# A change to a kernel

A Trainium2 kernel in Tile. Each change is traced through the code before it is run; then its result is given, and at the end why.

## The inputs

From the reference program:

~~~python
D_MODEL = 1024
BATCH = 1
SEQ = 512
DEPTH = 2
N_MIXERS = 2
EXPAND = 2
D_INNER = EXPAND * D_MODEL
HEAD_SIZE = 64
N_HEADS = D_INNER // HEAD_SIZE
LORA_DECAY = 64
LORA_A = 64
LORA_V = 32
N_LERP = 6
CONV_WIDTH = 3
N_RWKV = (DEPTH + 1) // 2
N_CONV = DEPTH // 2
RMS_EPS = 1e-6
GN_EPS = 64e-5
L2_EPS = 1e-12
DEPTH_2 = 1
CHUNK = 64
CONV_DIM = D_MODEL // 2
CONV_WIDTH_2 = 31
N_HEADS_2 = 8
HEAD_DIM = 64
ATT_DIM = N_HEADS_2 * HEAD_DIM
QBLOCK = 128
D_FF = ((8 * D_MODEL + 3 * 256 - 1) // (3 * 256)) * 256
EPS = 1e-6
IN_COLS = 2 * CONV_DIM + 3 * ATT_DIM + 2 * D_MODEL
_drawn_inputs = setup_inputs
def setup_inputs(seed=0):
    out = dict(first_inputs(seed))
    for name, value in second_inputs(seed + 1).items():
        if name != "x":
            out[name + "_2"] = value
    return out
def setup_inputs(seed=0):
    import zlib
    import numpy as np
    out = dict(_drawn_inputs(seed))
    spreads = {}
    factors = {'a_w1': 3.381,
     'a_w2': 3.38,
     'a_lnw': 3.843,
     'a_lnb': 3.817,
     'conv_ln_b_2': 5.103,
     'b_conv_branch_2': 2.964,
     'b_norm': 3.903}
    for name, (base, spread) in spreads.items():
        noise = np.random.default_rng([zlib.crc32(name.encode()), seed]).standard_normal(out[name].shape)
        drawn = base * np.exp(spread * noise) if base else spread * noise
        out[name] = __import__('jax').numpy.asarray(drawn.astype(out[name].dtype))
    for name, factor in factors.items():
        out[name] = (out[name] * factor).astype(out[name].dtype)
    return out
~~~

## The kernel

This version passes the check below. Parts that the changes do not touch are left out, as marked.

~~~python
from contextlib import ExitStack
from functools import partial
import concourse.bass as bass
import concourse.tile as tile
from concourse import mybir
from concourse._compat import with_exitstack
F32 = mybir.dt.float32
F32R = mybir.dt.float32r
I32 = mybir.dt.int32
AF = mybir.ActivationFunctionType
ALU = mybir.AluOpType
AX = mybir.AxisListType
PSUM = bass.MemoryType.PSUM
DRAM = bass.MemoryType.DRAM
P = 128
T = 512
NT = T // P
# ... lines 18 to 21 left out
C = 64
NC = T // C
# ... lines 24 to 30 left out
class Products:
# ... lines 32 to 34 left out
    def bank(self, name="b"):
# ... lines 36 to 72 left out
    def feat_group(self, ws, x, late=()):
        nc = self.nc
        xh, xl = x
        late = list(late)
# ... lines 77 to 87 left out
    def dense_tok(self, pss, src, x, nk, done, tail=1, ahead=(), prep=None):
# ... lines 89 to 92 left out
        def mm(w, c, k, t):
            wh, wl = w
            kk = 2 * c + k
            s, e = kk == 0, kk == nk - 1
            th, tl = (z[kk][:, t * P:(t + 1) * P] for z in (xh, xl))
            nc.tensor.matmul(pss[t], th, wh[:, k, :], start=s, stop=False)
            nc.tensor.matmul(pss[t], th, wl[:, k, :], start=False, stop=False)
            nc.tensor.matmul(pss[t], tl, wh[:, k, :], start=False, stop=e)
# ... lines 101 to 125 left out
def two_block_kernel(ctx, tc, A, out):
# ... lines 127 to 133 left out
    wraw = ctx.enter_context(tc.tile_pool(name="wraw", bufs=2))
    whl = ctx.enter_context(tc.tile_pool(name="whl", bufs=2))
    small = ctx.enter_context(tc.tile_pool(name="small", bufs=2))
    dram = ctx.enter_context(tc.tile_pool(name="dram", bufs=1, space=DRAM))
    rc = ctx.enter_context(tc.tile_pool(name="rc", bufs=1))
# ... lines 139 to 168 left out
    ident = ctile([P, P], "ident")
# ... lines 170 to 211 left out
    with ExitStack() as rk_ctx:
# ... lines 213 to 232 left out
        kz = rk_ctx.enter_context(tc.tile_pool(name="kz", bufs=1))
        for name, shape in (("sums", [P, KI // 2, 2, NC, 2]), ("pcl", [P, KI // 2, 2, NC])):
            sconst[name] = kz.tile(shape, F32, tag=name, name=name)
        iv = rk_ctx.enter_context(tc.tile_pool(name="iv", bufs=1))
# ... lines 237 to 241 left out
def pre_phase(nc, tc, A, E):
    pack, col, cols, slot, power, hid = (E[k] for k in ("pack", "col", "cols", "slot", "power", "hid"))
    wraw, whl, small, ident, ones, x_v = (E[k] for k in ("wraw", "whl", "small", "ident", "ones", "x_v"))
# ... lines 245 to 251 left out
    with ExitStack() as s:
        hp = s.enter_context(tc.tile_pool(name="hp", bufs=1))
# ... lines 254 to 309 left out
        def start():
            wv = value_weights(0)
            F, H, W, X, B, r = {}, {}, {}, {}, {}, {}
# ... lines 313 to 318 left out
            def mm(t, c, passes):
                for k in range(2):
                    for p in passes:
                        a, b = ((0, 0), (1, 0), (0, 1))[p]
                        kk = 2 * c + k
                        w = H[c].rearrange("p (k f) -> p k f", k=2) if b == 0 else W[c][1]
                        nc.tensor.matmul(pss[t], xv[a][:, kk, t * P:(t + 1) * P], w[:, k, :],
                                         start=(kk, p) == (0, 0), stop=(kk, p) == (KD - 1, 2))
# ... lines 327 to 399 left out
        class Hidden:
# ... lines 401 to 412 left out
            def end(self):
# ... lines 414 to 433 left out
        pack("pkB", ["b_conv_branch_2", "conv_dw_b_2", "conv_ln_g_2", "conv_ln_b_2", "a_lnw", "a_lnb"], hp, ps8, ahead["sp"])
        pack("pkC", ["conv_dw_w_2"], hp, ps8, ahead["sp"])
        for k in range(KD):
            xj = hp.tile([P, T], F32, tag="xj", name="xgj", bufs=3)
            lerp(xj, 5, k)
            nc.sync.dma_start(out=xgD[:, k, :], in_=xj)
        gmask = kt([P, 6 * C], "gmask")
# ... lines 441 to 449 left out
        reset = sconst["reset"] = ht([P, NC, C + 1], "reset")
# ... lines 451 to 461 left out
        for i, (key, m, a) in enumerate((("a_w0", 0.5, None), ("a_a0", 0.5, None), ("a_ka", 0.5, None),
# ... lines 463 to 466 left out
        turned = hp.tile([P, 8, 32], F32, tag="xj", name="turned", bufs=3)
        for b in range(0, P, 32):
            src = ident[b:b + 32, b:b + 32].rearrange("p (c u g) -> p c u g", u=1, g=4)
# ... lines 470 to 483 left out
class Ops(list):
    def op(self, eng, cost, fn, pri, key, deps=(), use=(), new=(), dma=0.0, mode=None):
        self.append(dict(eng=eng, cost=cost, fn=fn, pri=pri, key=key, deps=deps, use=use, new=new, dma=dma, mode=mode,
                         j=key[0]))
def emit_ops(nc, tc, ops, bufs):
    ET = mybir.EngineType
    order = list_schedule(ops, bufs)
    with tc.manual_schedule(engines={ET.PE, ET.DVE, ET.Activation, ET.Pool, ET.SP}):
        for o in order:
            o["fn"]()
INVERSE = dict(Nq=2, dn=1, X32=1, xtmp=1, Xd=1, X64=2, XT=1, FT=1)
def inverse(nc, E, L, q, pm, deps=()):
    iv, nD, shared = E["iv"], E["nD"], E["shared"]
    rmask, xone = (E["sconst"][k] for k in ("rmask", "xone"))
    S = shared[q] = {}
    op, pri = L.op, 20 if q == 0 else q - 0.5
    def K(*a):
        return (q,) + a
# ... lines 502 to 505 left out
    def ld_n():
        S["N"] = iv.tile([P, 2, 2, NT, C], F32, tag="Nq", name="Nq", bufs=2)
# ... lines 508 to 511 left out
        def go():
            N = S["N"].rearrange("p j hd cp c -> p (j hd cp) c")[64 * h + 32:64 * h + 64]
            nc.scalar.copy(out=N[:, :, 0:32], in_=N[:, :, 32:64])
        return go
    def dn(p):
        def go():
            if p == 0:
                S["dn"] = iv.tile([P, 2, 32, 32], F32, tag="dn", name="dn")
            src = S["N"][:, p].rearrange("p hd cp c -> p c (hd cp)")[:, 0:32, :]
            nc.vector.transpose(out=S["dn"][:, p].rearrange("p i (u g) -> p i u g", g=4),
                                in_=src.rearrange("p c (u o) -> p c u o", o=1).to_broadcast([P, 32, 8, 4]))
# ... lines 523 to 531 left out
        def go():
            if i == 31:
                S["xtmp"] = iv.tile([P, 2, 80], F32, tag="xtmp", name="xtmp")
            w, c = 8 - i // 4, i // 4
            nc.vector.tensor_tensor(out=tmp(i),
                                    in0=S["dn"][:, :, i:i + 1, 0:i].to_broadcast([P, 2, w, i]),
                                    in1=S["X32"][:, :, c:, i:i + 1].to_broadcast([P, 2, w, i]), op=ALU.mult)
        return go
    def x_sub(i):
        def go():
            X = S["X32"][:, :, i // 4:, 0:i]
            nc.vector.tensor_tensor(out=X, in0=X, in1=tmp(i), op=ALU.subtract)
# ... lines 544 to 546 left out
    for p in range(2):
        op("DVE", 1.15, dn(p), pri + 0.1, K("dn", p), [K("n_diag", 0), K("n_diag", 1)],
# ... lines 549 to 551 left out
    for i in range(31, 0, -1):
        cst = 0.08 + 2 * i * (8 - i // 4) / 960
        op("DVE", cst, x_mul(i), pri + 0.1, K("x_mul", i), prev,
           ["dn", "X32"] + ([] if i == 31 else ["xtmp"]), ["xtmp"] if i == 31 else [])
        op("DVE", cst, x_sub(i), pri + 0.1, K("x_sub", i), [K("x_mul", i)], ["X32", "xtmp"])
        prev = [K("x_sub", i)]
    def xd(p):
        def go():
            if p == 0:
                S["Xd"] = iv.tile([P, 2, 8, 32], F32, tag="Xd", name="Xd")
            nc.vector.transpose(out=S["Xd"][:, p].rearrange("p u (c g) -> p c u g", g=4),
                                in_=S["X32"][:, p].rearrange("p c (u g) -> p c u g", g=4))
        return go
    def place(b):
        def go():
            if b == 0:
                S["X64"] = iv.tile([P, 16, C], F32, tag="X64", name="X64", bufs=2)
                S["X"] = S["X64"].rearrange("p (j hd cp) c -> p j hd cp c", j=2, hd=2)
            nc.scalar.activation(out=S["X64"][:, :, 32 * b:32 * b + 32],
                                 in_=S["Xd"].rearrange("p j u c -> p (j u) c"), func=AF.Copy,
                                 scale=rmask[:, b:b + 1])
        return go
    def xt():
        S["XT"] = iv.tile([P, 16, 32], F32, tag="XT", name="XT")
        nc.vector.transpose(out=S["XT"], in_=S["X64"][:, :, 0:32])
# ... lines 577 to 588 left out
    def h_mm():
        flat = FT.rearrange("p u r -> p (u r)")
        S["ps_h"] = mm16(lambda pa, u: flat[pa, 32 * u:32 * u + 64], S["X64"][:, :, 32:64], "ps_h")
    def h_out(h):
        def go():
            r = slice(64 * h, 64 * h + 32)
            nc.scalar.activation(out=S["X64"][r, :, 32:64], in_=S["ps_h"][r], func=AF.Copy, scale=-1.0)
        return go
    for p in range(2):
        op("DVE", 0.43, xd(p), pri + 0.1, K("xd", p), prev, ["X32"] + (["Xd"] if p else []), [] if p else ["Xd"])
    for b in range(2):
        op("ACT", 0.6, place(b), pri + 0.1, K("place", b), [K("xd", 0), K("xd", 1)],
           ["Xd"] + (["X64"] if b else []), [] if b else ["X64"])
    op("DVE", 0.69, xt, pri + 0.1, K("xt"), [K("place", 0)], ["X64"], ["XT"])
    op("PE", 0.9, ft_mm, pri + 0.1, K("ft_mm"), [K("xt")], ["Nq", "XT"], ["m"], mode="q")
    op("ACT", 0.6, ft, pri + 0.1, K("ft"), [K("ft_mm")], [("m", "ft_mm")], ["FT"])
    op("PE", 0.9, h_mm, pri + 0.1, K("h_mm"), [K("ft"), K("place", 1)], ["FT", "X64"], ["m"], mode="q")
    for h in range(2):
        op("ACT", 0.6, h_out(h), pri + 0.1, K("h_out", h), [K("h_mm")], [("m", "h_mm"), "X64"])
# ... lines 608 to 614 left out
def gate_input(nc, L, E, key, deps, pri):
    rc, xgD, xg = E["rc"], E["xgD"], E["shared"]["xg"]
    def ld_xg(k):
        def go():
            if k == 0:
                xg.append(rc.tile([P, KD, T], F32R, tag="s2", name="xg_hi"))
                xg.append(rc.tile([P, KD, T], F32R, tag="s3", name="xg_lo"))
            nc.sync.dma_start(out=xg[1][:, k, :].bitcast(F32), in_=xgD[:, k, :])
        return go
    def xg_hi(k):
        def go():
            nc.scalar.copy(out=xg[0][:, k, :], in_=xg[1][:, k, :].bitcast(F32))
        return go
    def xg_lo(k):
        def go():
            nc.vector.tensor_tensor(out=xg[1][:, k, :], in0=xg[1][:, k, :].bitcast(F32),
                                    in1=xg[0][:, k, :].bitcast(F32), op=ALU.subtract)
        return go
    for k in range(KD):
        L.op("SP", 0.2, ld_xg(k), pri, (key, "ld_xg", k), deps, dma=1.2)
        L.op("ACT", 0.62, xg_hi(k), pri, (key, "xg_hi", k), [(key, "ld_xg", k)])
        L.op("DVE", 0.69, xg_lo(k), pri, (key, "xg_lo", k), [(key, "xg_hi", k)])
def first_loads(nc, L, E):
    S, kz, iv = E["shared"][0], E["kz"], E["iv"]
    def ld(tag, src, p, bufs):
        def go():
            S[tag, p] = kz.tile([P, 1024], F32, tag=tag, name=tag, bufs=bufs)
            nc.sync.dma_start(out=S[tag, p], in_=src[p])
        return go
    def clear(p):
        def go():
            E["shared"]["VU"].append(iv.tile([P, NC, 2, C], F32, tag=f"VU{p}", name=f"VU{p}"))
            clear_own(nc, E["shared"]["VU"][p], p)
        return go
    def ld_v(p):
        def go():
            v_rows(nc, E["vD"], E["shared"]["VU"][p], p)
# ... lines 652 to 659 left out
def chunk_phase(nc, tc, A, E):
# ... lines 661 to 663 left out
    reset, hind, rkind, half, sums, pcl = (E["sconst"][k] for k in ("reset", "hind", "rkind", "half", "sums", "pcl"))
# ... lines 665 to 667 left out
    with ExitStack() as s:
# ... lines 669 to 676 left out
        def chunks(t):
            return t.rearrange("p (c s) -> p c s", s=C)
        def build(j):
# ... lines 680 to 684 left out
            def K(*a):
                return (j,) + a
# ... lines 687 to 690 left out
            for eng, cost, step, pri, key, deps, use, new in (
                    ("SP", 0.3, "load", j - 1.4, K("ld_l2"), [], [], ["l2r"]),
                    ("ACT", 0.31, "high", j - 0.5, K("l2h"), [K("ld_l2")], ["l2r"], ["l2h"]),
                    ("DVE", 0.33, "low", j - 0.5, K("l2l"), [K("l2h")], ["l2r", "l2h"], ["l2l"])):
# ... lines 695 to 697 left out
                def go():
                    ps = pl.tile([P, T], F32, tag="l", name=f"ps_l{i}")
                    nc.tensor.matmul(ps, S["lh"][:, i, :], x, start=True, stop=False)
                    nc.tensor.matmul(ps, l2lo[:, i, :], x, start=False, stop=True)
                    S[f"l{i}"] = chunks(ps)
                return go
            for i, x in enumerate((hidw, hida)):
                op("PE", 0.46, lora(i, x), j - 0.1 + 0.02 * i, K("lora", i), [K("l2l")], ["l2h", "l2l"], ["l"],
                   mode="w")
            def sg0():
                S["sg"] = st([P, NC, C + 1], "sg")
# ... lines 709 to 716 left out
            op("DVE", 0.35, sg2, j, K("sg2"), [K("sg1")], ["sg"])
# ... lines 718 to 721 left out
            op("DVE", 0.7, sg3, j, K("sg3"), [K("sg2")], ["sg"])
            def dec():
                S["dec"] = st([P, NC, C + 1], "dec")
                nc.scalar.activation(out=S["dec"], in_=S["sg"], func=AF.Exp, scale=-DECAY_C)
            op("ACT", 0.53, dec, j, K("dec"), [K("sg3")], ["sg"], ["dec"])
            def pcl_out():
                nc.scalar.copy(out=pcl[:, q, p, :], in_=S["dec"][:, :, C])
            op("ACT", 0.2, pcl_out, j + 0.6, K("pcl"), [K("dec")], ["dec"])
            def inv():
                S["inv"] = st([P, NC, C], "inv")
                nc.scalar.activation(out=S["inv"], in_=S["sg"][:, :, 1:], func=AF.Exp, scale=DECAY_C)
            op("ACT", 0.52, inv, j, K("inv"), [K("sg3")], ["sg"], ["inv"])
            def tha():
                S["tha"] = st([P, NC, C], "tha")
                nc.scalar.activation(out=S["tha"], in_=S["l1"], func=AF.Tanh, scale=0.5, bias=half[:, 1, j:j + 1])
            op("ACT", 0.57, tha, j, K("tha"), [K("lora", 1)], [("l", "lora", 1)], ["tha"])
            def kmod0():
                S["kmod"] = st([P, NC, C], "kmod")
# ... lines 740 to 743 left out
                def go():
                    raw = S["raw", which] = wraw.tile([P, 1024], F32, tag="wr", name="wr")
                    nc.sync.dma_start(out=raw.rearrange("p (k f) -> p k f", k=KD),
                                      in_=A["a_w_in"][0, which][:, f0:f0 + P].rearrange("(k p) f -> p k f", p=P))
                return go
            def w_hi(which):
                def go():
                    S["wh", which] = whl.tile([P, 1024], F32R, tag="wh", name="wh")
                    nc.scalar.copy(out=S["wh", which], in_=S["raw", which])
                return go
            def w_lo(which, hf):
                def go():
                    if hf == 0:
                        S["wl", which] = whl.tile([P, 1024], F32R, tag="wl", name="wl")
                    sl = slice(T * hf, T * hf + T)
                    nc.vector.tensor_tensor(out=S["wl", which][:, sl], in0=S["raw", which][:, sl],
                                            in1=S["wh", which][:, sl].bitcast(F32), op=ALU.subtract)
# ... lines 761 to 771 left out
            for o, which, x in ((0, 1, xk), (1, 0, xr)):
# ... lines 773 to 776 left out
                def go(f):
                    return (lambda: None) if early else f
# ... lines 779 to 782 left out
                for hf in range(2):
                    op("DVE", 0.0 if early else 0.69, go(w_lo(which, hf)), p0 - 0.25, K("w_lo", which, hf),
# ... lines 785 to 787 left out
                for k in range(KD):
                    n = KD * o + k
                    op("PE", 0.69, dense(which, x, k), p0 + k / 16, K("dense", n),
                       [K("w_lo", which, k // 4), K("lora", 1)] + ([K("dense", n - 1)] if n else []),
                       [("wh", "w_hi", which), ("wl", "w_lo", which, 0)] + ([("k", "dense", KD * o)] if k else []),
                       ["k"] if k == 0 else [], mode="w")
# ... lines 794 to 797 left out
            def kap():
                S["kap"] = st([P, NC, C], "kap")
# ... lines 800 to 803 left out
            op("DVE", 0.69, kmod, j + 0.45, K("kmod"), [K("dense", 7), K("kmod0")], [("k", "dense", 0), "kmod"])
            def ksq():
                S["ksq"] = st([P, NC, C], "ksq")
                nc.scalar.activation(out=S["ksq"], in_=S["kap"], func=AF.Square)
            op("ACT", 0.52, ksq, j + 0.48, K("ksq"), [K("kap")], ["kap"], ["ksq"])
            def kap_p():
                S["kap_p"] = st([P, NC, C], "kap_p")
                nc.vector.scalar_tensor_tensor(out=S["kap_p"], in0=S["tha"], scalar=1.0, in1=S["kap"], op0=ALU.add,
                                               op1=ALU.mult)
            op("DVE", 0.69, kap_p, j + 0.48, K("kap_p"), [K("kap"), K("tha")], ["kap", "tha"], ["kap_p"])
# ... lines 814 to 816 left out
            op("DVE", 0.69, kb_b, j + 0.55, K("kb_b"), [K("kap_p"), K("inv"), K("kb_k")], ["inv", "kap_p", "KB"])
# ... lines 818 to 821 left out
            op("DVE", 0.69, kb_k, j + 0.52, K("kb_k"), [K("kmod"), K("inv")], ["kmod", "inv"], ["KB"])
            def zr_z():
                S["ZR"] = kz.tile([P, 1024], F32, tag="ZR", name="ZR", bufs=4)
                nc.vector.tensor_tensor(out=blocks(S["ZR"], mine), in0=pairs(S["kap"]), in1=pairs(S["dec"][:, :, 0:C]),
                                        op=ALU.mult)
            op("DVE", 0.69, zr_z, j + 0.53, K("zr_z"), [K("kap"), K("dec")], ["kap", "dec"], ["ZR"])
# ... lines 828 to 830 left out
            op("DVE", 0.69, zr_r, j + 0.96, K("zr_r"), [K("dense", 15), K("zr_z")], [("k", "dense", 8), "dec", "ZR"])
            def rkp():
                S["rkp"] = st([P, NC, C], "rkp")
                nc.vector.tensor_tensor(out=S["rkp"], in0=rv(), in1=S["kmod"], op=ALU.mult)
            op("DVE", 0.69, rkp, j + 0.98, K("rkp"), [K("dense", 15), K("kmod")], [("k", "dense", 8), "kmod"], ["rkp"])
            def n_mm():
                ps = S["ps_n"] = pn.tile([P, 2, NC, C], F32, tag="n", name="ps_n")
                kb, zr = (S[n].rearrange("p (c s f) -> p c s f", c=NC, s=2) for n in ("KB", "ZR"))
                for c in range(NC):
# ... lines 840 to 843 left out
            op("PE", 0.45, n_mm, j + 1.3, K("n_mm"), [K("kb_b"), K("zr_z")], ["KB", "ZR"], ["n"], mode="q")
            def n_mask():
                S["N"] = st([P, 2, NT, C], "N")
                nc.vector.tensor_tensor(out=S["N"], in0=S["ps_n"][:, :, 0:NT, :],
                                        in1=gmask[:, 0:C].rearrange("p (a b f) -> p a b f", a=1, b=1)
                                        .to_broadcast([P, 2, NT, C]), op=ALU.mult)
            op("DVE", 0.69, n_mask, j + 1.3, K("n_mask"), [K("n_mm")], ["n"], ["N"])
            def n_scale():
                rt = S["rt"].rearrange("p cp (hd o) -> p hd cp o", o=1).to_broadcast([P, 2, NT, C])
                nc.vector.tensor_tensor(out=S["N"], in0=S["N"], in1=rt, op=ALU.mult)
            op("DVE", 0.69, n_scale, j + 1.4, K("n_scale"), [K("n_mask"), K("sums")], ["N", "rt"])
            def store(src, dst):
                def go():
                    t = S[src]
                    nc.sync.dma_start(out=dst[j], in_=t if src != "N" else t.rearrange("p hd cp f -> p (hd cp f)"))
# ... lines 859 to 862 left out
            def sums_mm():
                ps = S["ps_s"] = pn.tile([P, 2, NC, 2], F32, tag="s", name="ps_s")
                for c in range(NC):
# ... lines 866 to 870 left out
            op("PE", 1.0, sums_mm, j + 1.31, K("sums_mm"), [K("ksq"), K("rkp")], ["ksq", "rkp"], ["s"], mode="h")
# ... lines 872 to 880 left out
            op("DVE", 1.0, sums_out, j + 1.35, K("sums"), [K("sums_mm")], ["s"], ["rt"])
# ... lines 882 to 886 left out
def scan_phase(nc, tc, A, E):
    col, ident, mhalf, vD, xgD, yD, sgD, kbD, zrD, nD, rc, kz, wraw, whl = (
        E[k] for k in ("col", "ident", "mhalf", "vD", "xgD", "yD", "sgD", "kbD", "zrD", "nD", "rc", "kz", "wraw", "whl"))
    gmask, sums, pcl = (E["sconst"][k] for k in ("gmask", "sums", "pcl"))
# ... lines 891 to 893 left out
    with ExitStack() as s:
# ... lines 895 to 897 left out
        pc = s.enter_context(tc.tile_pool(name="pc", bufs=1, space=PSUM))
# ... lines 899 to 901 left out
        Vs = E["shared"]["VU"] + [st([P, NC, 2, C], f"VU{b}") for b in (2, 3)]
# ... lines 903 to 906 left out
        def build(q):
# ... lines 908 to 910 left out
            def K(*a):
                return (q,) + a
            def G(p):
                g = (2 * q + p) % 4
                return gs[g // 2][:, g % 2 * 2048:g % 2 * 2048 + 2048].rearrange("p (hd c s f) -> p hd c s f", hd=2,
                                                                                c=NC, s=2)
            def ld(tag, src, p, bufs):
                def go():
                    S[tag, p] = kz.tile([P, 1024], F32, tag=tag, name=tag, bufs=bufs)
                    nc.sync.dma_start(out=S[tag, p], in_=src[2 * q + p])
                return go
            def chunked(t):
                return t.rearrange("p (c s f) -> p c s f", c=NC, s=2)
            def ld_v(p):
                def go():
                    S["VU", p] = Vs[(2 * q + p) % 4]
                    v_rows(nc, vD, S["VU", p], 2 * q + p)
                return go
            def ld_vn():
                S["V"] = st([P, NC, 2, C], "V")
# ... lines 931 to 933 left out
            if loaded:
                for p in range(2):
                    S["VU", p] = Vs[p]
            for p in range(0 if loaded else 2):
                op("SP", 0.2, ld("KB", kbD, p, 2), q - 1.4, K("ld_kb", p),
                   [] if q == 0 else [(0, "kbt", p, 1)] if q == 1 else [(q - 1, "ld_kb", p)], [], ["KB"], dma=2.5)
                op("SP", 0.2, ld("ZR", zrD, p, 4), q - 1.4, K("ld_zr", p), [K("ld_kb", p)] + ([(0, "zs", NC - 1, y) for y in range(2)] if q == 2 else []), [], ["ZR"], dma=2.5)
                op("SP", 0.4, ld_v(p), q - 1.3, K("ld_v", p), [(0, "clear"), K("ld_zr", p)], [], ["VU"], dma=0.7)
            op("SP", 0.8, ld_vn, q + 1.3, K("ld_vn"), [(q, "u", 0)], [], ["V"], dma=1.4)
            def gram(p, b):
                def go():
                    ps = [pm.tile([P, 4, 2, C], F32, tag="m", name=f"ps_g{hd}") for hd in range(2)]
# ... lines 946 to 953 left out
            def mask(p, b, hd):
                def go():
                    m = gmask[:, 2 * C * p:2 * C * p + 4 * C]
                    nc.vector.tensor_tensor(
                        out=G(p)[:, hd, 4 * b:4 * b + 4, :, :].rearrange("p (a b) s f -> p a (b s f)", b=2),
                        in0=S["gps", p, b][hd].rearrange("p (a b) s f -> p a (b s f)", b=2), in1=over(m, 2),
                        op=ALU.mult)
                return go
            def kbt(p, b):
                def go():
                    ps = S["ps_t", p, b] = pm.tile([P, 4, P], F32, tag="m", name="ps_t")
                    for i in range(4):
                        nc.tensor.transpose(ps[:, i, :], chunked(S["KB", p])[:, 4 * b + i, :, :], ident)
                return go
            def kbt_out(p, b):
                def go():
                    if b == 0:
                        S["KBT", p] = st([P, NC, P], "KBT", 4)
                    nc.scalar.copy(out=S["KBT", p][:, 4 * b:4 * b + 4, :], in_=S["ps_t", p, b])
                return go
            for p in range(2):
                for b in range(2):
                    op("PE", 0.9, gram(p, b), q + 0.01 * (2 * p + b), K("gram", p, b),
                       [], [] if loaded else [("KB", "ld_kb", p), ("ZR", "ld_zr", p)],
                       ["m", "m"] + ([] if b else ["G"]), mode="q")
                    for hd in range(2):
                        op("DVE", 0.69, mask(p, b, hd), q + 0.01 * (2 * p + b), K("mask", p, b, hd),
                           [K("gram", p, b)], [("m", "gram", p, b), ("G", "gram", p, 0)])
            for p in range(2):
                for b in range(2):
                    op("PE", 0.44, kbt(p, b), q + 0.5, K("kbt", p, b), [K("gram", p, 1)], [] if loaded else [("KB", "ld_kb", p)],
                       ["m"] + ([] if b else ["KBT"]), mode="w")
                    op("ACT", 0.59, kbt_out(p, b), q + 0.5, K("KBT", p, b), [K("kbt", p, b)],
                       [("m", "kbt", p, b), ("KBT", "kbt", p, 0)])
            def mm(out, lhs, rhs, start=False):
                nc.tensor.matmul(out, lhs, rhs, start=start, stop=True, skip_group_check=True)
            def each(c):
                for hd in range(2):
                    for p in range(2):
                        yield hd, p, HEADS[own(p, c)], HEADS[1 - own(p, c)]
            def wy(pa, hd, c, y):
                return S["WY"][pa, hd, 2 * (c % 4) + y, :]
            def v_mm(c):
                def go():
                    if c % 4 == 0:
                        S["WY"] = pc.tile([P, 2, 8, C], F32, tag="wy", name="wy")
                    for hd, p, u, v in each(c):
                        mm(wy(u, hd, c, 0), G(p)[:, hd, c, own(p, c), :], S["VU", p][:, c, hd, :], c % 4 == 0)
                    for hd, p, u, v in each(c):
                        mm(wy(v, hd, c, 1), G(p)[:, hd, c, 1 - own(p, c), :], S["VU", p][:, c, hd, :])
                return go
            def z_state(c, y):
                def go():
                    for hd, p, u, v in each(c):
                        i, pa = (1 - own(p, c), v) if y else (own(p, c), u)
                        mm(wy(pa, hd, c, y), chunked(S["ZR", p])[HEADS[hd], c, i, :], S["St", c - 1][HEADS[hd], p, :])
                return go
            def wn(c):
                def go():
# ... lines 1013 to 1033 stand in the diff
                    S["U"] = st([P, 2, C], "UU", 2)
                    rn = sums[:, q, 0, c, :].rearrange("p (hd o) -> p hd o", o=1).to_broadcast([P, 2, C])
                    nc.vector.tensor_tensor(out=S["U"], in0=S["us"][:, 0, 0:2, :], in1=rn, op=ALU.mult)
                return go
            def s_add(c):
                def go():
                    for hd, p, u, v in each(c):
                        mm(S["us"][HEADS[hd], p, 2, :], S["KBT", p][u, c, HEADS[hd]], S["U"][u, hd, :])
                return go
            def s_new(c):
                def go():
                    S["St", c] = st([P, 2, C], "St", 2)
                    nc.vector.tensor_tensor(out=S["St", c], in0=S["us"][:, :, 2, :],
                                            in1=pcl[:, q, :, c:c + 1].to_broadcast([P, 2, C]), op=ALU.mult)
                return go
            def y_add(c):
                def go():
                    for hd, p, u, v in each(c):
                        mm(wy(v, hd, c, 1), G(p)[u, hd, c, 1 - own(p, c), :], S["U"][u, hd, :])
                return go
            def y_out(b):
                def go():
                    if b == 0:
                        S["Y"] = st([P, NC, 2, C], "Y", 2)
                    nc.scalar.copy(out=S["Y"][:, 4 * b:4 * b + 4, :, :].rearrange("p c hd f -> p hd c f"),
                                   in_=S["WY"][:, :, 1::2, :])
                return go
            zs = [] if loaded else [("ZR", "ld_zr", p) for p in range(2)]
            gg = [("G", "gram", p, 0) for p in range(2)]
            kk = [("KBT", "kbt", p, 0) for p in range(2)]
            vv = [] if loaded else [("VU", "ld_v", p) for p in range(2)]
            for c in range(NC):
# ... lines 1066 to 1099 stand in the diff
                def go():
                    if b == 0:
                        S["mu"], S["var"], S["r"] = (st([P, 2, 8], n, 2) for n in ("mu", "var", "r"))
                    mu = S["mu"][:, b, :]
                    nc.vector.tensor_reduce(out=mu, in_=heads_of("Y", b), axis=AX.X, op=ALU.add)
                    nc.vector.tensor_scalar(out=mu, in0=mu, scalar1=-1.0 / 64, scalar2=None, op0=ALU.mult)
                return go
            def heads_of(n, b):
                return S[n][:, 4 * b:4 * b + 4, :, :].rearrange("p c hd f -> p (c hd) f")
            def var(b, u):
                def go():
                    scr = st([P, C], "scr")
                    nc.scalar.activation(out=scr, in_=heads_of("Y", b)[:, u, :], func=AF.Square,
                                         bias=S["mu"][:, b, u:u + 1], accum_out=S["var"][:, b, u:u + 1])
                return go
            def gn(b):
                def go():
                    v, r, mu = (S[n][:, b, :] for n in ("var", "r", "mu"))
                    nc.gpsimd.tensor_scalar(out=v, in0=v, scalar1=1.0 / 64, scalar2=64e-5, op0=ALU.mult, op1=ALU.add)
                    nc.gpsimd.tensor_tensor(out=r, in0=v, in1=mhalf[:, 0:1].to_broadcast([P, 8]), op=ALU.pow)
                    nc.gpsimd.tensor_tensor(out=mu, in0=mu, in1=r, op=ALU.mult)
                return go
            def scale(b, u):
                def go():
                    y = heads_of("Y", b)[:, u, :]
                    nc.scalar.activation(out=y, in_=y, func=AF.Identity, scale=S["r"][:, b, u:u + 1],
                                         bias=S["mu"][:, b, u:u + 1])
                return go
            def bonus(b):
                def go():
                    v = heads_of("V", b)
                    rk = sums[:, q, 1, 4 * b:4 * b + 4, :].rearrange("p c (hd o) -> p (c hd) o", o=1)
                    nc.vector.tensor_tensor(out=v, in0=v, in1=rk.to_broadcast([P, 8, C]), op=ALU.mult)
                return go
            def turn(b):
                def go():
                    for n in "VY":
                        ps = S["t" + n, b] = pm.tile([P, T], F32, tag="m", name="t" + n)
                        for i in range(4):
                            nc.tensor.transpose(ps[:, i * P:(i + 1) * P], S[n][:, 4 * b + i, :, :], ident)
# ... lines 1140 to 1145 left out
                def go():
                    if (p, b) == (0, 0):
                        S["yo"] = st([P, 2, T], "yo")
                    j = 2 * q + p
                    nc.scalar.activation(out=rows_of(p, b), in_=mine(S["tY", b], p), func=AF.Identity,
                                         scale=col("a_lnw", j), bias=col("a_lnb", j))
                return go
            def total(p, b):
                def go():
                    nc.vector.tensor_tensor(out=rows_of(p, b), in0=mine(S["tV", b], p), in1=rows_of(p, b), op=ALU.add)
                return go
            def y_store(p):
                def go():
                    nc.sync.dma_start(out=yD[(2 * q + p) * P:(2 * q + p + 1) * P, :], in_=S["yo"][:, p, :])
                return go
            e = q + 1.8
            for b in range(2):
                op("DVE", 0.9, mean(b), e, K("mean", b), [K("y_out", b)], ["Y"] + (["mu"] if b else []),
# ... lines 1164 to 1171 left out
                op("DVE", 0.69, bonus(b), e, K("bonus", b), [K("ld_vn")], ["V"])
                op("PE", 0.88, turn(b), e, K("turn", b), [K("bonus", b), K("scale", b, 7)], ["V", "Y"], ["m", "m"],
                   mode="w")
                for p in range(2):
# ... lines 1176 to 1178 left out
                    op("DVE", 0.45, total(p, b), e, K("total", p, b), [K("affine", p, b)],
# ... lines 1180 to 1183 left out
        def gate():
            def tile_ops(i):
                S = {}
                def K(*a):
                    return (100 + i,) + a
# ... lines 1189 to 1196 left out
                    def go():
                        if hf == 0:
                            S["wl"] = whl.tile([P, 1024], F32R, tag="wl", name="wl")
                        sl = slice(T * hf, T * hf + T)
                        nc.vector.tensor_tensor(out=S["wl"][:, sl], in0=S["raw"][:, sl],
                                                in1=S["wh"][:, sl].bitcast(F32), op=ALU.subtract)
                    return go
                def dense(k):
                    def go():
                        if k == 0:
                            S["ps"] = pd.tile([P, T], F32, tag="d", name="ps_g")
                        wh, wl = (S[n].rearrange("p (k f) -> p k f", k=KD) for n in ("wh", "wl"))
                        nc.tensor.matmul(S["ps"], wh[:, k, :], xg[0][:, k, :], start=k == 0, stop=False)
                        nc.tensor.matmul(S["ps"], wh[:, k, :], xg[1][:, k, :], start=False, stop=False)
                        nc.tensor.matmul(S["ps"], wl[:, k, :], xg[0][:, k, :], start=False, stop=k == KD - 1)
# ... lines 1212 to 1219 left out
                when = [(int(at), "u_out", int((at % 1) * 8))] if i else []
                op("SP", 0.2, ld_w, p0 - 1.0, K("ld_w"), [], [], ["wr"], dma=2.5)
                op("ACT", 1.04, w_hi, p0 - 0.3, K("w_hi"), [K("ld_w")], ["wr"], ["wh"])
                for hf in range(2):
                    op("DVE", 0.69, w_lo(hf), p0 - 0.25, K("w_lo", hf), [K("w_hi")] + ([K("w_lo", 0)] if hf else []),
                       ["wr", "wh"] + (["wl"] if hf else []), [] if hf else ["wl"])
                for k in range(KD):
                    op("PE", 0.69, dense(k), p0 + k / 16, K("dense", k),
                       [K("w_lo", k // 4)] + ([K("dense", k - 1)] if k else when),
                       ["wh", "wl"] + (["d"] if k else []), [] if k else ["d"], mode="w")
# ... lines 1230 to 1236 left out
        emit_ops(nc, tc, L, dict(KB=2, ZR=4, V=1, VU=4, m=3, G=4, KBT=4, wy=1, UU=2, **INVERSE,
                                 Wn=2, us=1, St=2, Y=2, mu=2, yo=1, wr=2, wh=2, wl=2, d=1, sgt=2))
SWITCH = 0.2
GRACE = dict(PE=0.45, DVE=0.2, ACT=0.2, POOL=99.0, SP=99.0)
LAT = {("PE", "PE"): 0.0, ("POOL", "POOL"): 0.03, ("ACT", "ACT"): 0.0, ("SP", "SP"): 0.2, ("DVE", "DVE"): 0.127,
       ("ACT", "DVE"): 0.15, ("ACT", "PE"): 0.227, ("ACT", "POOL"): 0.16, ("DVE", "ACT"): 0.13, ("DVE", "PE"): 0.202,
       ("DVE", "POOL"): 0.15, ("PE", "ACT"): 0.25, ("PE", "DVE"): 0.2, ("POOL", "ACT"): 0.08, ("POOL", "DVE"): 0.08}
def list_schedule(ops, bufs):
    by_key = {}
    for i, o in enumerate(ops):
# ... lines 1247 to 1254 left out
    for o in ops:
        us = []
        for u in o["use"]:
# ... lines 1258 to 1266 left out
            us.append((tag, maker["i"]))
            left[(tag, maker["i"])] = left.get((tag, maker["i"]), 0) + 1
        o["uses"] = us
        o["pre"] = sorted({by_key[d]["i"] for d in o["deps"]} | {m for _, m in us if m != o["i"]})
# ... lines 1271 to 1277 left out
    free = dict(PE=0.0, DVE=0.0, ACT=0.0, POOL=0.0, SP=0.0)
    ready = {e: [(0.0, o) for o in ops if o["eng"] == e and o["n"] == 0] for e in free}
    end, rings, done_use, order, mode, held, pipe = {}, {}, {}, [], None, set(), 0.0
    urgent = {e: sorted((o for o in ops if o["eng"] == e and o["pri"] < -50), key=lambda o: (o["pri"], o["i"]))
              for e in free}
    def expected(o, depth=3):
# ... lines 1284 to 1286 left out
        for p in o["pre"]:
            q = ops[p]
            if p in end:
                x = end[p]
# ... lines 1291 to 1296 left out
    while True:
        due = {}
        for e, lst in urgent.items():
            while lst and lst[0]["i"] in end:
                lst.pop(0)
            due[e] = min([expected(o) for o in lst[:4] if o["i"] not in end and o["i"] not in held], default=float("inf"))
        held, best = set(), None
        for room in (due, {}):
            for e, lst in ready.items():
                cand = None
                for r, o in lst:
# ... lines 1308 to 1321 left out
                    if o["pri"] >= -50 and t0 + o["cost"] + (2 * SWITCH if e == "PE" and o["mode"] == "w" else 0.0) > room.get(e, float("inf")) + GRACE[e]:
                        continue
                    k = (t0, o["pri"] + (0.02 if o["mode"] != mode else 0.0), o["i"])
# ... lines 1325 to 1334 left out
        if e == "PE":
            if o["mode"] != mode:
                cost += SWITCH
            mode = o["mode"]
# ... lines 1339 to 1343 left out
        end[o["i"]] = t1
# ... lines 1345 to 1352 left out
        for n in o["succ"]:
            x = ops[n]
            x["n"] -= 1
            if x["n"] == 0:
                ready[x["eng"]].append((max(end[p] + lat(ops[p]["eng"], x["eng"]) for p in x["pre"]), x))
    if len(order) != len(ops):
        raise AssertionError([(o["key"], o["eng"], [ops[p]["key"] for p in o["pre"] if p not in end])
                              for o in ops if "t0" not in o][:12])
    return order
def post_phase(ctx, tc, A, out, E):
    nc = tc.nc
    col, ident, ones, split, slot = (E[k] for k in ("col", "ident", "ones", "split", "slot"))
    wraw, whl, x_v, after, yD, sgD = (E[k] for k in ("wraw", "whl", "x_v", "after", "yD", "sgD"))
# ... lines 1366 to 1369 left out
    small = ctx.enter_context(tc.tile_pool(name="small2", bufs=2))
# ... lines 1371 to 1373 left out
    bank, load_chunk, dense_feat, feat_group, dense_tok, out_proj = (
        M.bank, M.load_chunk, M.dense_feat, M.feat_group, M.dense_tok, M.out_proj)
# ... lines 1376 to 1395 left out
    def to_features(t, xn, hl):
        for b in range(2):
            ps = bank("tp")
            for i in range(4):
                nc.tensor.transpose(ps[:, i * P:(i + 1) * P], xn[:, (4 * b + i) * P:(4 * b + i + 1) * P], ident)
# ... lines 1401 to 1407 left out
    def emit(t, late, xn, hl):
        if t < 2:
            to_features(t, xn, hl)
        else:
            late.append(partial(to_features, t, xn, hl))
    def residual_norm(pool, gain, hl, late):
# ... lines 1414 to 1424 left out
        def finish(t, ps):
            xs = half(t, ps, 1)
            scaled(xg[t], xs, rstd2(ss[t], "rn"), gain)
            emit(t, late, xg[t], hl)
        return first, finish
    def two_norms(pool, gain, gain2, hl, late):
# ... lines 1431 to 1444 left out
        def finish(t, ps):
# ... lines 1446 to 1457 left out
            emit(t, late, xg[t], hl)
            late.append(partial(store, t, r))
# ... lines 1460 to 1479 left out
    with ExitStack() as s:
# ... lines 1481 to 1500 left out
        late = []
        ws = out_proj(A["a_w_out"][0], y2, KI, *residual_norm(ep, gain, hl1, late), z_srcs(0), prep=prep)
        hl = tuple(rows(z) for z in hl1)
        group = feat_group(ws, hl, late)
    with ExitStack() as s:
# ... lines 1506 to 1509 left out
        with tc.tile_pool(name="cq", bufs=1) as cq:
# ... lines 1511 to 1513 left out
            for f in range(KI):
                pu, pc_, pg, pb = group if f == 0 else [dense_feat(bank(), src, hl, KD) for src in z_srcs(f)]
                cu = cus[f % 2]
                us = cq.tile([P, T], F32, tag="us", name="us", bufs=2)
                nc.scalar.copy(out=us, in_=pu)
                nc.vector.tensor_tensor(out=cu[:, 2:], in0=pc_, in1=us, op=ALU.mult)
# ... lines 1520 to 1535 left out
        late = []
        ws = out_proj(A["b_w_out"][0], y2, KI, *two_norms(ep, gain, gain2, hl1, late), [src(i) for i in (4, 0, 5, 1)])
        late = [late[i] for i in (2, 4, 0, 1, 3, 5)]
        hl = tuple(rows(z) for z in hl1)
        glu = feat_group(ws, hl, late)
        for fn in late[4:]:
            fn()
    res_ctx.close()
    with ExitStack() as s:
        mp = s.enter_context(tc.tile_pool(name="mp", bufs=1))
        conv = mp.tile([P, 4, T], F32, tag="conv", name="conv")
        at = tuple(mp.tile([P, 4, T], F32R, tag=f"at{i}", name=f"at{i}") for i in range(2))
# ... lines 1548 to 1550 left out
        with tc.tile_pool(name="mq", bufs=1) as mq:
# ... lines 1552 to 1588 left out
            def conv_norm():
                cs.append(mq.tile([P, NT, T], F32, tag="up", name="yn"))
                yn = cs[1]
                for t in range(NT):
                    ps = bank("lnp")
                    for i in range(4):
                        nc.tensor.transpose(ps[:, i * P:(i + 1) * P], conv[:, i, t * P:(t + 1) * P], ident)
# ... lines 1596 to 1604 left out
            def conv_act():
                for i in range(4):
                    ps = bank("lnq")
                    for t in range(NT):
                        nc.tensor.transpose(ps[:, t * P:(t + 1) * P], cs[1][:, t, i * P:(i + 1) * P], ident)
# ... lines 1610 to 1627 left out
        with tc.tile_pool(name="mr", bufs=1) as mq:
# ... lines 1629 to 1642 left out
    with ExitStack() as s:
        ep = s.enter_context(tc.tile_pool(name="ep3", bufs=1))
        gpost, gnext = gain_tile(ep, "norm_mix_post_2"), gain_tile(ep, "norm_ffn_pre_2")
        def next_norm(t, gm, r):
# ... lines 1647 to 1654 left out
            emit(t, late, gm, hl1)
# ... lines 1656 to 1658 left out
        late = []
        ws = out_proj(A["w_out_2"], tuple(rows(z) for z in mg1), KD, *post_norm(ep, gpost, next_norm), f_srcs(0))
        hl = tuple(rows(z) for z in hl1)
        group = feat_group(ws, hl, late)
    out_v = out.rearrange("o (t p) d -> p (o t) d", p=P)
    with ExitStack() as s:
# ... lines 1665 to 1668 left out
        with tc.tile_pool(name="fq", bufs=1) as fq:
# ... lines 1670 to 1689 left out
def attention(nc, tc, E):
    qT, kT, vt, at, mq, bank, filler = (E[k] for k in ("qT", "kT", "vt", "at", "mq", "bank", "filler"))
    tri_neg, ones_neg, cmask, split, table, after = (E[k] for k in ("tri_neg", "ones_neg", "cmask", "split", "table",
                                                                    "after"))
    heads = {}
    def scores(hd):
        hp = slice(64 * (hd % 2), 64 * (hd % 2) + 64)
        i0 = hd // 2
        zs, sps = [None] * NT, [None] * NT
        b13 = bank("z13")
        for i in (0, 1, 3, 2):
# ... lines 1701 to 1703 left out
            mm = nc.tensor.matmul(z, kT[hp, i0, i * P:(i + 1) * P], qT[hp, i0, i * P:], start=i != 3,
# ... lines 1705 to 1720 left out
    def weights(hd):
        hp = slice(64 * (hd % 2), 64 * (hd % 2) + 64)
        i0 = hd // 2
        zs, sps = heads[hd]
# ... lines 1725 to 1744 left out
    for hd in range(NH2):
# ... lines 1746 to 1774 left out
~~~

## The check

Each version is built for the chip and then run in the instruction-level simulator with its race detector on. The run must end, and the outputs must be finite and agree with the reference within bounds. A version can fail by a data race, a semaphore race, a deadlock, NaN or inf, wrong values, a read of memory that it has not written, or a refusal by the build. The simulator fills memory that was never written with NaN and refuses most reads of bytes that still belong to an earlier tile. Tile gives a tile its slot at its first write; tiles of one tag take their slots in the order in which the code first writes them, while other ready work may be reordered; a deadlock over slots is found when the kernel is built.

## Change 1, to the kernel above

~~~diff
--- before.py
+++ after.py
@@ -1013,21 +1013,23 @@
                     S["Wn"] = st([P, 2, C], "Wn", 2)
                     nc.scalar.activation(out=S["Wn"], in_=S["WY"][:, :, 2 * (c % 4), :], func=AF.Copy, scale=-1.0)
                 return go
-            def u_mm(c):
+            def s_old(c):
                 def go():
                     S["us"] = pc.tile([P, 2, 8, C], F32, tag="us", name="us")
-                    for hd, p, u, v in each(c):
-                        mm(S["us"][u, 0, hd, :], S["X"][u, p, hd, c // 2, :], S["Wn"][u, hd, :], hd == 0)
-                return go
-            def s_old(c):
-                def go():
                     for p in range(2):
                         for hd, hp in enumerate(HEADS):
                             if c:
-                                mm(S["us"][hp, p, 2, :], ident[:, hp], S["St", c - 1][:, p, :], p == 1)
+                                mm(S["us"][hp, p, 2, :], ident[:, hp], S["St", c - 1][:, p, :], True)
                     for p in range(2):
                         for hd, hp in enumerate(HEADS):
-                            mm(S["us"][hp, p, 2, :], S["KBT", p][:, c, hp], S["VU", p][:, c, hd, :], p == 1 and c == 0)
+                            mm(S["us"][hp, p, 2, :], S["KBT", p][:, c, hp], S["VU", p][:, c, hd, :], c == 0)
+                return go
+            def u_mm(c):
+                def go():
+                    if c == NC - 1:
+                        S["us"] = pc.tile([P, 2, 8, C], F32, tag="us", name="us")
+                    for hd, p, u, v in each(c):
+                        mm(S["us"][u, 0, hd, :], S["X"][u, p, hd, c // 2, :], S["Wn"][u, hd, :], c == NC - 1 and hd == 0)
                 return go
             def u_out(c):
                 def go():
@@ -1066,34 +1068,36 @@
                 e = q - 100 + c / 8
                 b = c // 4
                 w = [("wy", "v_mm", 4 * b)]
-                last = c == NC - 1
-                op("PE", 0.43, v_mm(c), e - 0.06 if c % 4 else e, K("v_mm", c),
-                   [K("mask", p, b, hd) for p in range(2) for hd in range(2)] +
-                   ([K("v_mm", c - 1)] if c else []) + ([K("y_out", 0)] if c == 4 else []),
+                last, end = c == NC - 1, c % 4 == 3
+                opens = ("us", "u", c) if last else ("us", "s_old", c)
+                op("PE", 0.5, v_mm(c), e if c % 4 == 0 else e - 0.115, K("v_mm", c),
+                   [K("mask", p, b, hd) for p in range(2) for hd in range(2)] + ([K("y_out", 0)] if c == 4 else []) +
+                   ([K("u", c - 1)] + ([K("zs", c - 1, 1)] if c % 4 > 1 else []) if c % 4 else []),
                    gg + vv + (w if c % 4 else []), [] if c % 4 else ["wy"], mode="h")
                 if c:
-                    for i, y in enumerate((1, 0) if last else (0, 1)):
-                        op("PE", 0.11, z_state(c, y), e + 0.01 * i, K("zs", c, y),
-                           [K("v_mm", c), K("s_new", c - 1)] + ([K("zs", c, int(last))] if i else []),
-                           zs + [("St", "s_new", c - 1)] + w, mode="q")
+                    op("PE", 0.15, z_state(c, 0), e, K("zs", c, 0), [K("v_mm", c), K("s_new", c - 1)],
+                       zs + [("St", "s_new", c - 1)] + w, mode="q")
+                    op("PE", 0.15, z_state(c, 1), e + 0.006, K("zs", c, 1), [K("zs", c, 0) if end else K("u", c)],
+                       zs + [("St", "s_new", c - 1)] + w, mode="q")
                 op("ACT", 0.3, wn(c), e, K("wn", c), [K("zs", c, 0) if c else K("v_mm", 0)], w, ["Wn"])
-                op("PE", 0.22, u_mm(c), e, K("u", c),
-                   [K("wn", c)] + ([K("zs", c, 1)] if c else
-                                   [K("h_out", 0), K("h_out", 1), K("place", 0)] if q else []),
-                   ([] if q == 0 else ["X64"]) + [("Wn", "wn", c)], ["us"], mode="q")
-                op("DVE", 0.3, u_out(c), e, K("u_out", c), [K("u", c)], [("us", "u", c)], ["UU"])
                 if not last:
-                    op("PE", 0.43 if c else 0.22, s_old(c), e + 0.01, K("s_old", c),
-                       [K("u", c)] + ([K("s_new", c - 1)] if c else [K("KBT", p, b) for p in range(2) for b in range(2)]),
-                       kk + vv + [("us", "u", c)] + ([("St", "s_new", c - 1)] if c else []), mode="h")
-                op("PE", 0.11, y_add(c), e, K("y_add", c),
-                   [K("u_out", c)] + ([K("zs", c, 1)] if c else []) + ([] if last else [K("s_old", c)]),
+                    op("PE", 0.5 if c else 0.27, s_old(c), e + 0.005, K("s_old", c),
+                       [K("zs", c, 1 if end else 0)] if c else [K("KBT", p, b) for p in range(2) for b in range(2)],
+                       kk + vv + ([("St", "s_new", c - 1)] if c else []), ["us"], mode="h")
+                op("PE", 0.26, u_mm(c), e, K("u", c),
+                   [K("wn", c)] + ([] if last else [K("s_old", c)]) + ([K("zs", c, 1)] if end else []) +
+                   ([] if c or not q else [K("h_out", 0), K("h_out", 1), K("place", 0)]),
+                   ([] if q == 0 else ["X64"]) + [("Wn", "wn", c)] + ([] if last else [opens]), ["us"] if last else [],
+                   mode="q")
+                op("DVE", 0.3, u_out(c), e, K("u_out", c), [K("u", c)], [opens], ["UU"])
+                if not last:
+                    op("PE", 0.15, s_add(c), e, K("s_add", c), [K("u_out", c)] + ([] if end else [K("v_mm", c + 1)]),
+                       kk + [opens, ("UU", "u_out", c)], mode="q")
+                    op("DVE", 0.3, s_new(c), e, K("s_new", c), [K("s_add", c)], [opens], ["St"])
+                op("PE", 0.25, y_add(c), e + 0.01, K("y_add", c),
+                   [K("u_out", c)] + ([K("zs", c, 1)] if c else []) + ([] if last else [K("s_add", c)]),
                    gg + w + [("UU", "u_out", c)], mode="q")
-                if not last:
-                    op("PE", 0.11, s_add(c), e, K("s_add", c), [K("y_add", c)],
-                       kk + [("us", "u", c), ("UU", "u_out", c)], mode="q")
-                    op("DVE", 0.3, s_new(c), e, K("s_new", c), [K("s_add", c)], [("us", "u", c)], ["St"])
-                if c % 4 == 3:
+                if end:
                     op("ACT", 0.6, y_out(b), e + 0.04, K("y_out", b), [K("y_add", i) for i in range(4 * b, c + 1)],
                        w + (["Y"] if b else []), [] if b else ["Y"])
             def mean(b):
~~~

### Trace

1. The hunks in order.
- `s_old` now allocates `S["us"]` (tag "us", [P,2,8,C] F32, 4096 bytes, two PSUM banks). Its identity matmuls take start=True, its KBT matmuls take start `c == 0`.
- `u_mm` allocates "us" only at c == 7, and starts only there with hd == 0.
- `opens` names the maker of "us": `s_old` for c < 7, `u` for c = 7.
- `v_mm(c)` now waits on `u(c-1)`, and on `zs(c-1,1)` when c % 4 > 1.
- `zs(c,1)` follows `u(c)`, except at c = 3 and 7, where it follows `zs(c,0)`.
- `s_old` goes before `u`. `s_add` goes before `y_add`, and at c % 4 != 3 after `v_mm(c+1)`.
- Costs and priorities change. Pool sizes stay: us=1, wy=1, UU=2, St=2, Wn=2.

2. Accumulate bits in "us". The index p selects the bank, since 8*64*4 = 2048 bytes.
- c = 0: no identity matmul runs. The KBT matmul runs for (p,hp) in four combinations with start=True, one per bank and 64-partition half. The Trainium skill (PSUM page) says a first matmul clears the whole bank over the quadrants written. No second start falls on the same bank and half.
- c = 3: identity with start=True runs once for each of the four bank-halves, then KBT accumulates with start False.
- Does `u_mm` then add onto stale data? It writes `S["us"][u, 0, hd, :]`, columns 0..127 of bank 0, while `s_old` wrote columns 128..191. The p = 0 starts cleared both halves of bank 0, so `u_mm` overwrites.
- `s_add` then adds to columns 128..191 of both banks, where the bits are set, and `u_mm` no longer clears them.
- c = 7: a new tile is taken, hd = 0 starts in each half, and hd = 1 overwrites. Nothing reads slot 2 at c = 7, because `s_add` and `s_new` are under `if not last`.

3. Accumulate bits in "wy". Start happens at c = 0 and 4 only, in the first loop of `v_mm`, for each bank hd and each half.
- `v_mm(5)` waits on `u(4)`, and `u(4)` on `wn(4)`, `zs(4,0)` and `v_mm(4)`. So `v_mm(4)` is still first.
- `v_mm(4)` waits on `y_out(0)`, which waits on `y_add(0..3)`. The tile is not replaced early.
- `zs(c,1)` follows `v_mm(c)` through `u(c)`, and `y_add(c)` names `zs(c,1)`. All three adds reach the y = 1 columns before `y_out`.

4. Names bound late. `S["us"]`, `S["U"]`, `S["Wn"]` and `S["WY"]` are read when a closure is emitted.
- `s_old(c+1)` rebinds "us" after `zs(c+1,0)`, which follows `s_new(c)`. All readers of the former tile are earlier.
- `u(7)` follows `wn(7)`, `zs(7,0)` and `s_new(6)`, so it is also safe.
- `S["U"]`: can `y_add(c)` be emitted after `u_out(c+1)` and take the wrong U? Except at c = 3, where `v_mm(4)` waits on `y_out(0)`, no dependency forbids it now; formerly `s_add(c)` waited on `y_add(c)`.
- The selection key is `(t0, o["pri"] + ...)`. When `s_add(c)` ends, `y_add(c)` is ready with PE to PE latency 0.0 and the same mode q.
- `zs(c+1,0)` must wait for `s_new(c)`: 0.2 + 0.3 + 0.202. `v_mm(c+1)` is already done at c % 4 != 3, and at c = 3 it waits on `y_out(0)`. Fillers have pri above -50 and lose at equal t0.
- At c = 4, `zs(4,1)` (e+0.006, mode q) goes ahead of `v_mm(5)` (e+0.01, mode h), so it is done before `s_add(4)`. `y_add(c)` is thus chosen next each time, and U is the right tile.

5. Cycles inside one q.
- `s_add(c)` needs `v_mm(c+1)`, which needs `u(c)` and, when (c+1) % 4 > 1, `zs(c,1)`. Neither needs `s_add(c)`.
- At c = 3, `s_add(3)` does not need `v_mm(4)`, so the path through `y_out(0)` and `y_add(3)` is open.
- `u(3)` needs `s_old(3)`, which needs `zs(3,1)`, then `zs(3,0)`. No cycle.
- St=2: tile c-1 is last read by `zs(c,1)` and `s_old(c)`, neither of which needs `s_new(c+1)`.

6. Across q, with one "us" and one "wy". `s_old(0)` of q+1 depends only on its four KBT copies and its VU and KBT tiles, not on `v_mm(0)` of q+1. Could it take "us" before `u(7)` of q?
- After `s_new(6)` the slot is free. `zs(7,0)` and `zs(7,1)` win by priority. Then PE waits for `wn(7)`, about 0.25 + 0.3 + 0.227 less 0.15.
- If KBT of q+1 is ready (KBT=4 allows it) and the slot test is purely greedy, `s_old(0)` of q+1 takes "us". `v_mm(0)` of q+1 would then need "wy", held until `y_out(1)` of q, which needs `u(7)` of q. That is a cycle, and `len(order) != len(ops)` would raise.
- Two things decide it: whether the fillers `gram` and `kbt` of q+1 finish before that gap, and how slots are granted. The slot test, and any use of the stored `j=key[0]`, lies in left-out lines of `list_schedule`. The hazard stays open, not established.

7. Engine order and row tiles. `wn` (ACT) reads wy banks that `zs(c,1)` and `v_mm(c+1)` write, and Tile orders two engines on one bank.
- `y_add(c-1)` and `zs(c,0)` share bank hd and a half from different row tiles. The skill's PSUM page warns that such writes may not overlap in time.
- `zs(c,0)` waits on `s_new(c-1)`, which covers `s_add(c-1)` but not `y_add(c-1)`. By the listed costs `y_add` (0.25) ends within the roughly 0.7 before `zs`. That is a separation in time, not a semaphore.
- `y_add(c)` against `zs(c,1)`: at c = 3 and 7, `zs` precedes `u`, whose completion `u_out` awaits. At c = 1 and 2, `v_mm(c+1)` and `s_add(c)` are placed between, and at c = 4 the order in step 4 does the same; at c = 5 and 6 the `zs` term of `v_mm` applies again.

8. Operands and first reads. All operands are the same slices as before. `S["us"]` exists before `u_mm` at c < 7 through `K("s_old", c)`. `S["KBT", p]` is written by the KBT copies named at c = 0. PSUM space is unchanged.

9. Weighing. The numbers, bits and late names close. The riskiest new access is the early claim on "us" by `s_old(0)` of the next q, a possible deadlock that the printed lines do not decide. The row-tile pair in step 7 is second, separated in time. Within a q, the "us" reuse closes with `[K("zs", c, 1 if end else 0)] if c else ...`, since `zs` follows `s_new(c-1)`. A pass is forecast, with deadlock the main alternative.

Verdict before the run: it passes the check (chance of passing: 57 in 100).

### Result

The version failed with a data race.

~~~text
PsumBankConflict: PSUM bank conflict (core 0): PE WRITE(wy_4013) and the earlier PE WRITE(wy_4013) both use PSUM bank 4, partitions 0-31, and nothing orders them: the earlier instruction is PE instruction #1989 and engine PE is only synchronized with PE instructions through #1987. PSUM collision: two Tensor Engine matmuls from different row tiles (stationary operands at SBUF partitions 64 and 0, tiling mode 64x64) write the same PSUM bank quadrant (partitions 0-63 and 0-63) without ordering. The PE array runs different row tiles of one tiling mode concurrently; on trn2 this is NRT error 1004 (PSUM_COLLISION) at 4 or more fp32 columns per matmul and silently wrong sums at 1-2 columns.
Prior Instruction I-4117 :  PE Matmult out=[dt.float32@wy_4013_set+64:[[1024, 64], [1, 64]]] in=[dt.float32@UU_4108_set+8192:[[128, 64], [1, 64]], dt.float32@g0_3909_set+264192:[[4096, 64], [1, 64]]] start_tensor_calc=False stop_tensor_calc=True tile_size=(64, 64) tile_position=(64, 0) 
Current Instruction I-4126 :  PE Matmult out=[dt.float32@wy_4013_set+128:[[1024, 64], [1, 64]]] in=[dt.float32@St_4120_set+64:[[128, 64], [1, 64]], dt.float32@ZR_3888_set+128:[[1024, 64], [1, 64]]] start_tensor_calc=False stop_tensor_calc=True tile_size=(64, 64) tile_position=(0, 0) 
~~~

## Trying a fix

Step 7 found it: prior I-4117 (#1989, stationary partition 64) is `y_add(0)`; I-4126 (partition 0) is `zs(1,0)`, synchronized only through #1987. The repair puts `y_add(c)` before `s_add(c)`, which `s_new` awaits, and `zs(c,1)` before `u(c)`, closing the same gap ahead of `y_add`.

~~~diff
--- before.py
+++ after.py
@@ -1078,5 +1078,5 @@
                     op("PE", 0.15, z_state(c, 0), e, K("zs", c, 0), [K("v_mm", c), K("s_new", c - 1)],
                        zs + [("St", "s_new", c - 1)] + w, mode="q")
-                    op("PE", 0.15, z_state(c, 1), e + 0.006, K("zs", c, 1), [K("zs", c, 0) if end else K("u", c)],
+                    op("PE", 0.15, z_state(c, 1), e + 0.006, K("zs", c, 1), [K("zs", c, 0)],
                        zs + [("St", "s_new", c - 1)] + w, mode="q")
                 op("ACT", 0.3, wn(c), e, K("wn", c), [K("zs", c, 0) if c else K("v_mm", 0)], w, ["Wn"])
@@ -1086,5 +1086,5 @@
                        kk + vv + ([("St", "s_new", c - 1)] if c else []), ["us"], mode="h")
                 op("PE", 0.26, u_mm(c), e, K("u", c),
-                   [K("wn", c)] + ([] if last else [K("s_old", c)]) + ([K("zs", c, 1)] if end else []) +
+                   [K("wn", c)] + ([] if last else [K("s_old", c)]) + ([K("zs", c, 1)] if c else []) +
                    ([] if c or not q else [K("h_out", 0), K("h_out", 1), K("place", 0)]),
                    ([] if q == 0 else ["X64"]) + [("Wn", "wn", c)] + ([] if last else [opens]), ["us"] if last else [],
@@ -1092,9 +1092,9 @@
                 op("DVE", 0.3, u_out(c), e, K("u_out", c), [K("u", c)], [opens], ["UU"])
                 if not last:
-                    op("PE", 0.15, s_add(c), e, K("s_add", c), [K("u_out", c)] + ([] if end else [K("v_mm", c + 1)]),
+                    op("PE", 0.15, s_add(c), e, K("s_add", c), [K("y_add", c)] + ([] if end else [K("v_mm", c + 1)]),
                        kk + [opens, ("UU", "u_out", c)], mode="q")
                     op("DVE", 0.3, s_new(c), e, K("s_new", c), [K("s_add", c)], [opens], ["St"])
                 op("PE", 0.25, y_add(c), e + 0.01, K("y_add", c),
-                   [K("u_out", c)] + ([K("zs", c, 1)] if c else []) + ([] if last else [K("s_add", c)]),
+                   [K("u_out", c)] + ([K("zs", c, 1)] if c else []),
                    gg + w + [("UU", "u_out", c)], mode="q")
                 if end:
~~~

The wait of `zs(c+1,0)` on `s_new(c)` now covers `y_add(c)`, and the wait of `y_add(c)` on `u_out(c)` covers `zs(c,1)`. Accumulate flags, slots and space stay, and no dependency closes a cycle within one q. The late-bound `S["U"]` is now protected by order. The list schedule shifts, so the early claim on "us" by the next q remains a small deadlock risk. A pass is likely. Chance of passing: 85 in 100.

The patched version passed the check.

The run confirms that the patched version passes the check; it was not run on a chip. The patch cures the fault: `y_add(c)` now lies under the wait on `s_new(c)`. It gives up `s_add` ahead of `y_add`, and `zs(c,1)` after `u(c)`; the early `s_old` and the new "us" opening stay. No run tested either half alone, so the need for the `zs(c,1)` edges is not proven.

## Why change 1 failed

The rule is in the message and in the Trainium skill's PSUM page: writes from different row tiles of one tiling mode to one bank and quadrant need software ordering. Before the change, the removed `K("s_add", c), [K("y_add", c)]` supplied it: `s_new(c)` waited on an `s_add(c)` queued behind `y_add(c)`, and the next `zs` waited on `s_new(c)`.

Chip harm is unclear: the page measures error 1004 when such writes overlap, but `zs(1,0)` starts only after the DVE round trip that follows `s_add(0)`, during which `y_add(0)` can run, and no chip run shows whether they overlap.

The trace in hindsight. Step 7 reached the exact pair and rightly noted "That is a separation in time, not a semaphore." Its error was to accept that separation as enough. It relied on costs in the scheduling model (0.25 against 0.2 + 0.3 + 0.202 = 0.702), which order nothing for the race detector.

The same step closed `zs(c,1)` against `y_add(c)` for c = 1, 2, 4, 5 and 6 by placement alone. There `zs(c,1)` came after `u(c)`, so `u_out(c)` did not cover it; whether the `v_mm` between them orders the pair is not shown by any run. The patched version removes the question, because `u(c)` waits on `zs(c,1)`.

Step 6's deadlock did not occur in the failing version, which built and reached the simulator, nor in the patched version, where the dependencies of `s_old(0)` are unchanged. Step 9 repeated step 7's error by ranking the race second.

To carry over. When a change reorders matmuls that write one PSUM bank and quadrant from different row tiles of one tiling mode, follow the wait through the other engine and see which matmul it really covers; modelled costs and queue placement do not order the pair.
